# A change to a kernel

A Trainium2 kernel in Tile. Each change is traced through the code before it is run; then its result is given, and at the end why.

## The inputs

From the reference program:

~~~python
D_MODEL = 2048
BATCH = 1
SEQ = 256
DEPTH = 1
CHUNK = 64
N_MEM = 256
N_BRANCH = 3
D_CONV = D_MODEL // 2
CONV_WIDTH = 31
ATTN_HEAD_DIM = 64
D_ATTN = D_MODEL // 2
N_ATTN_HEADS = D_ATTN // ATTN_HEAD_DIM
LEFT_CHUNKS = 8
BAND = LEFT_CHUNKS + 1
MAX_REL = 256
N_MEM_HEADS = 4
D_MEM = D_MODEL // 2
MEM_HEAD_DIM = D_MEM // N_MEM_HEADS
D_FF = ((8 * D_MODEL // 3 + 255) // 256) * 256
FFN_CONV_WIDTH = 3
D_IN = 2 * D_CONV + 3 * D_ATTN + D_MEM + N_BRANCH * D_MODEL
SPLITS = (2 * D_CONV, 2 * D_CONV + 3 * D_ATTN, 2 * D_CONV + 3 * D_ATTN + D_MEM)
EPS = 1e-6
NEG_INF = -1e30
HEAD_DIM = 64
N_MIXERS = 4
HEADS_PER_MIXER = 8
GROUP_WIDTH = HEADS_PER_MIXER * HEAD_DIM
MIX_WIDTH = N_MIXERS * GROUP_WIDTH
N_HEADS_TOTAL = N_MIXERS * HEADS_PER_MIXER
SCALE = HEAD_DIM ** -0.5
REL_BUCKETS = 32
REL_MAX_DIST = 2048
DILATED_CONFIGS = ((128, 1), (512, 4), (2048, 16))
SWA_WINDOW = 128
SWA_KV_HEADS = 2
MOBA_BLOCK = 256
MOBA_TOPK = 3
NSA_KV_HEADS = 2
NSA_CMP_BLOCK = 32
def setup_inputs(seed=0):
    out = dict(first_inputs(seed))
    for name, value in second_inputs(seed + 1).items():
        if name != "x":
            out[name + "_2"] = value
    return out
def setup_inputs(seed=0):
    import zlib
    import numpy as np
    out = dict(_drawn_inputs(seed))
    spreads = {}
    factors = {'mem_norm_g': 7.987,
     'gate_b': 2.787,
     'conv_b': 2.804,
     'conv_ln_b': 5.496,
     'rel_bias': 4.691,
     'ffn_conv_b': 2.709,
     'norm1_g_2': 8.0,
     'norm2_g_2': 3.362,
     'nsa_pe_k_2': 8.0,
     'nsa_cmp_w1_k_2': 2.932,
     'nsa_cmp_w2_k_2': 2.779,
     'sinks_2': 64.0,
     'mix_norm_g_2': 8.0,
     'final_g_2': 7.968}
    for name, (base, spread) in spreads.items():
        noise = np.random.default_rng([zlib.crc32(name.encode()), seed]).standard_normal(out[name].shape)
        drawn = base * np.exp(spread * noise) if base else spread * noise
        out[name] = __import__('jax').numpy.asarray(drawn.astype(out[name].dtype))
    for name, factor in factors.items():
        out[name] = (out[name] * factor).astype(out[name].dtype)
    return out
~~~

## The kernel

This version passes the check below. Parts that the changes do not touch are left out, as marked.

~~~python
from collections import deque
from contextlib import ExitStack
import numpy as np
import concourse.bass as bass
import concourse.tile as tile
from concourse import mybir
from concourse.masks import make_identity
F32 = mybir.dt.float32
F32R = mybir.dt.float32r
AF = mybir.ActivationFunctionType
OP = mybir.AluOpType
AX = mybir.AxisListType
T = 256
D = 2048
NKT = D // 128
EPS = 1e-6
NEG = -1e30
# ... lines 18 to 26 left out
        self.before, self.after = before, after
        self.kk = max(1, 2048 // self.C)
        self.banks = None
class Kernel:
# ... lines 31 to 45 left out
        self.psum = ctx.enter_context(tc.tile_pool(name="psum", bufs=1, space=P))
        self.free_banks, self.bank_of = deque(range(8)), {}
        self.dram = ctx.enter_context(tc.tile_pool(name="dram", bufs=1, space=bass.MemoryType.DRAM))
        self.tmp = ctx.enter_context(tc.tile_pool(name="tmp", bufs=2))
# ... lines 50 to 62 left out
    def bank(self):
        b = self.free_banks.popleft()
        t = self.psum.tile([128, 512], F32, name=self.name("ps"), tag=f"ps{b}")
        self.bank_of[id(t)] = (b, t)
        return t
    def done(self, *ts):
        for t in ts:
            self.free_banks.append(self.bank_of.pop(id(t))[0])
# ... lines 71 to 89 left out
    def _load(self):
        src, n = self.loads[self.loaded]
        wt = self.U(ring=True)
# ... lines 93 to 98 left out
    def _split(self, c):
        n, off, width = c[:3]
        t, size = self.loads[n]
        wt = t[:, off:off + width]
# ... lines 103 to 117 left out
    def _mm(self, g, j, wh, wl):
        nc = self.nc
        first, last = j == 0, j == len(g.kts) - 1
# ... lines 121 to 126 left out
        for b in range(nb):
            ps = g.banks[b]
            if g.tm:
# ... lines 130 to 133 left out
                ts = slice(tt * 128, tt * 128 + 128)
# ... lines 135 to 173 left out
    def bg(self, q, fn):
        self.queues.setdefault(q, deque()).append(fn)
# ... lines 176 to 186 left out
    def flush(self, q, until=None):
        d = self.queues.get(q)
        while d and (until is None or until not in self.reached):
            d.popleft()()
# ... lines 191 to 196 left out
    def free(self, *ts):
        for t in ts:
            u, _, ring = self.unit_of.pop(id(t))
            (self.ring if ring else self.free_units).append(u)
            self.resize(0)
# ... lines 202 to 239 left out
        ps = self.bank()
# ... lines 241 to 249 left out
        st = {}
# ... lines 251 to 262 left out
    def small(self, shape, tag, bufs=2, dt=F32):
        return self.tmp.tile(shape, dt, name=self.name(tag), tag=tag, bufs=bufs)
    def rstd(self, ss, n, width):
        nc = self.nc
        r = self.small([128, 16], "rstd", 3)
        nc.scalar.activation(r[:, :width], ss, AF.Sqrt, bias=self.eps, scale=1.0 / n)
        nc.vector.reciprocal(r[:, :width], r[:, :width])
        return r
    def table(self, f):
        self.nc.scalar.activation(self.small([128, 1], "se", 4), self.eps, f)
    def to_fm(self, xs, kt, units, scale):
        nc = self.nc
        ps = self.bank()
# ... lines 276 to 289 left out
        for tt in range(2):
# ... lines 291 to 303 left out
    def load_norm(self, src, g, key):
        nc = self.nc
        st = {}
# ... lines 307 to 310 left out
        def norm(tt):
            x = st["x"][tt]
            sq = self.U()
            ss = self.small([128, 1], "ss", 4)
# ... lines 315 to 328 left out
    def copy(self, out, src, scale=None):
        self.turn = not getattr(self, "turn", False)
        if self.turn:
            if scale is None:
                self.nc.scalar.copy(out, src)
            else:
                self.nc.scalar.activation(out, src, AF.Identity, scale=scale)
        elif scale is None:
            self.nc.vector.tensor_copy(out, src)
        else:
            self.nc.vector.tensor_scalar(out, src, scale, None, op0=OP.mult)
    def out_to_fm(self, o, h, l, kt, scale=None, rev=True):
        nc = self.nc
        ps = self.bank()
# ... lines 343 to 360 left out
    def block1(self):
# ... lines 362 to 383 left out
        def square(n):
            sq = self.small([128, 512], "ev")
            c = n % 4 * 512
            nc.scalar.activation(sq, mem[n // 4][:, c:c + 512], AF.Square, accum_out=self.ss[:, n:n + 1])
        def mem_rstd():
            ss = self.small([128, 2], "ss2")
# ... lines 390 to 393 left out
        self.ss = self.ctile([128, 8], "ss0")
# ... lines 395 to 404 left out
        self.add(Gemm(wkv, mn, mk, cols=(0, 1024)))
# ... lines 406 to 437 left out
        def keep(key, scale=None, rev=False):
# ... lines 439 to 446 left out
        self.add(Gemm(wkv, mn2, mv, cols=(1024, 2048), tm=True, after=lambda: self.free_hl(self.mn)))
# ... lines 448 to 464 left out
        self.add(Gemm(w_in, xn, gt, cols=(1024, 2048)))
        self.add(Gemm(w_in, xn, a, cols=(0, 1024), after=after_a))
# ... lines 467 to 491 left out
                    self.bg("ev", lambda: nc.gpsimd.tensor_add(m, m, t))
# ... lines 493 to 497 left out
                        self.bg("ev", lambda: nc.vector.scalar_tensor_tensor(
                            l[:, s], m, 0.5, h[:, s].bitcast(F32), op0=OP.mult, op1=OP.subtract))
# ... lines 500 to 505 left out
        for order, (br, key, w, q) in enumerate(((1, "att", "w_attn_out", "attn"), (2, "mem", "w_mem_out", "attn"),
                                                 (0, "conv", "w_conv_out", "conv"))):
# ... lines 508 to 535 left out
        def after_o():
            self.free_hl(mhl)
            fm(1)
            ss = self.small([128, 2], "ss2")
            nc.vector.tensor_reduce(ss, self.ss.rearrange("p (t k) -> p t k", t=2), axis=AX.X, op=OP.add)
            r = self.rstd(ss, D, 2)
            def spread():
                rest = self.spread_tokens(r)
                def end():
# ... lines 545 to 554 left out
    def pipeline(self, q, items, lag, pad=0):
        end = max(n + (len(it) - 1) * lag for n, it in enumerate(items)) + 1
        for a in range(end):
            def go(a=a):
                for s in range(9, -1, -1):
                    n = a - s * lag
                    if 0 <= n < len(items) and s < len(items[n]):
                        items[n][s]()
            self.bg(q, go)
            for _ in range(pad):
                self.bg(q, lambda: None)
# ... lines 566 to 572 left out
    def head_stages(self, qf, kf, v, bias, G, n, sink=None, fin=None, last=False):
        nc = self.nc
        st = {}
        def scores():
# ... lines 577 to 586 left out
            for t, (s, bs) in enumerate(((slice(0, 128), slice(128, 256)), (slice(128, 384), slice(0, 256)))):
                nc.vector.tensor_tensor_reduce(p[:, s], sc[:, s], B[:, bs], op0=OP.add, op1=OP.max,
                                               scale=1.0, scalar=NEG, accum_out=mx[:, t:t + 1])
# ... lines 590 to 630 left out
        def done(G, grp):
            if grp == 0:
                self.H["att"] = [[self.U(F32R), self.U(F32R)]]
            h, l = self.H["att"][0]
            self.out_to_fm(G["o"], h, l, grp * 2)
# ... lines 636 to 713 left out
        st = {}
# ... lines 715 to 784 left out
    def ffn(self):
# ... lines 786 to 792 left out
        NB = (DFF + 1023) // 1024
# ... lines 794 to 808 left out
        def val(blk, nb):
            def evac(b, ps):
# ... lines 811 to 815 left out
                def go():
# ... lines 817 to 819 left out
                    if b == nb - 1:
                        self.free(u)
                self.bg("ev", go)
            return evac
        def gate(blk, nb):
            stages = [[] for _ in range(nb)]
            def evac(b, ps):
                if b == 0:
                    S["u"] = self.U()
                s = slice(b * 512, b * 512 + 512)
                u, L = S["u"], {}
                self.times(u[:, s], ps, self.Rh)
                def s0():
                    g = L["g"] = self.small([128, 512], "prob", 3)
                    conv(g, u[:, s], 44 + blk * 8 + b * 2)
                    if b == nb - 1:
                        self.free(u)
                def s1():
                    L["t"] = self.small([128, 512], "pts", 3)
                    nc.scalar.activation(L["t"], L["g"], AF.Tanh, scale=0.5)
                    nc.gpsimd.tensor_mul(L["g"], L["g"], S["val"][:, s])
                    if b == nb - 1:
                        self.free(S["val"])
                def s2():
# ... lines 844 to 846 left out
                    nc.scalar.activation(hid[blk][0][:, s], L["g"], AF.Copy, scale=0.5)
# ... lines 848 to 851 left out
                stages[b] = [s0, s1, s2, s3]
                if b == nb - 1:
                    self.pipeline("ev", stages, 1, 1)
                    self.bg("ev", lambda: self.reached.add(("hid", blk)))
            return evac
        def down(blk, cb):
            last = blk == NB - 1
            def evac(b, ps):
# ... lines 860 to 863 left out
                if last:
                    self.final1(tt, c)
            return evac
        def add_down(blk):
            kts = range(blk * 8, min(44, blk * 8 + 8))
            for cb in range(2):
                fin = None
                if cb == 1:
                    fin = lambda: (self.free(*hid[blk]), self.after_ffn() if blk == NB - 1 else None)
                def xh(j):
                    if j == 0:
                        self.flush("ev", ("hid", blk))
                    return self.xget([hid[blk]])(j)
                self.add(Gemm(wd, xh, down(blk, cb), kts=kts,
                              cols=(cb * 1024, cb * 1024 + 1024), tm=True, after=fin))
# ... lines 879 to 886 left out
    def prepare2(self):
# ... lines 888 to 890 left out
        self.mod = self.dram.tile([6, D], F32, name="mod", tag="mod")
        def vectors():
# ... lines 893 to 895 left out
            t = self.small([128, 16], "rstd", 3)
            nc.scalar.activation(t, self.col["c"], AF.Tanh, scale=0.5)
            nc.vector.scalar_tensor_tensor(self.col["c"], t, 1.0, self.col["c"], op0=OP.add, op1=OP.mult)
            nc.vector.tensor_scalar(self.col["c"], self.col["c"], 0.5, None, op0=OP.mult)
        def tables():
# ... lines 901 to 905 left out
            def rest():
                ps = self.bank()
# ... lines 908 to 917 left out
        def start(g):
            A[g] = self.U()
            nc.gpsimd.memset(A[g], 0.0)
            nc.gpsimd.dma_start(A[g][0:1, :], i["ada_b_2"][:, order[g] * D:order[g] * D + D])
        def use(g, kt, wt):
            if g == 0 and kt == 0:
                self.flush("norm", "c")
                start(0)
            a = A[g]
            nc.vector.scalar_tensor_tensor(a, wt, self.col["c"][:, kt:kt + 1], a, op0=OP.mult, op1=OP.add)
# ... lines 928 to 932 left out
        def total(g):
            a = A.pop(g)
            for k in range(4):
                ps = self.bank()
                s = slice(k * 512, k * 512 + 512)
                nc.tensor.matmul(ps[0:1, :], self.ones[:, 0:1], a[:, s], start=True, stop=True)
                nc.scalar.copy(a[0:1, s], ps[0:1, :])
                self.done(ps)
            nc.gpsimd.dma_start(self.mod[order[g]:order[g] + 1, :], a[0:1, :])
            self.free(a)
# ... lines 943 to 946 left out
        def second():
# ... lines 948 to 956 left out
            u = self.small([128, 16], "rstd", 3)
            nc.vector.tensor_reduce(u, t.rearrange("p (k e) -> p e k", e=16), axis=AX.X, op=OP.add)
            def rest():
                ps = self.bank()
                nc.tensor.matmul(ps[:, 0:16], self.ones, u, start=True, stop=True)
                nc.tensor.transpose(ps[0:16, 128:256], A2, self.ident)
                nc.scalar.copy(self.rc, ps[:, 0:16])
                v = self.small([128, 128], "ln")
                nc.scalar.copy(v[0:16, :], ps[0:16, 128:256])
# ... lines 966 to 974 left out
        for g in range(6):
            for kt in range(16):
                src = i["ada_w_2"][0, kt * 128:kt * 128 + 128, order[g] * D:order[g] * D + D]
                self.side.append((src, D, lambda wt, g=g, kt=kt: use(g, kt, wt)))
    def row(self, src):
        t = self.U()
        self.nc.gpsimd.dma_start(t, src.to_broadcast([128, D]) if len(src.shape) == 2 else src)
        return t
    def final1(self, tt, c):
        nc = self.nc
        if not hasattr(self, "hf"):
            self.flush("ada")
            self.flush("norm")
            self.fg = self.row(self.i["final_norm_g"].rearrange("(a n) -> a n", a=1))
            self.hf = [self.U(), self.U()]
            self.s2 = self.ctile([128, 16], "s2")
            self.xn, self.raw = self.hl_big(), []
        s, k = slice(c, c + 512), tt * 4 + c // 512
        o, f = self.h[tt][:, s], self.hf[tt][:, s]
        (nc.gpsimd if k in (4, 5, 6) else nc.vector).tensor_mul(f, o, self.fg[:, s])
        def squares():
            j1, j2 = self.small([128, 512], "ev"), self.small([128, 512], "ev")
            nc.scalar.activation(j1, o, AF.Square, accum_out=self.s2[:, k:k + 1])
            nc.scalar.activation(j2, f, AF.Square, accum_out=self.s2[:, 8 + k:9 + k])
        self.bg("ev", squares)
        def raw(kt):
            if kt % 8 == 0:
                self.raw.append(self.U())
            ps = self.bank()
# ... lines 1004 to 1007 left out
            for j in range(2):
                self.copy(self.low(kt + j), ps[:, j * 256:j * 256 + 256], self.col["A1"][:, kt + j:kt + j + 1])
# ... lines 1010 to 1015 left out
    def after_ffn(self):
# ... lines 1017 to 1020 left out
        self.flush("ev")
        self.flush("norm")
        ss = self.small([128, 4], "ss4")
        nc.vector.tensor_reduce(ss, self.s2.rearrange("p (t k) -> p t k", t=4), axis=AX.X, op=OP.add)
        v, z = ss[:, 0:2], ss[:, 2:4]
        w = self.small([128, 2], "ss2")
        nc.vector.tensor_scalar(ss, ss, 1.0 / D, None, op0=OP.mult)
# ... lines 1028 to 1031 left out
        r = self.small([128, 16], "rstd", 3)
        nc.scalar.activation(r[:, 0:4], ss, AF.Sqrt)
# ... lines 1034 to 1037 left out
        self.free(*self.h)
        self.free(self.fg)
        self.x = self.hf
        for tt in range(2):
            for c in range(0, D, 512):
                x = self.x[tt][:, c:c + 512]
                self.later("norm", 1, lambda tt=tt, x=x: nc.gpsimd.tensor_scalar(x, x, r[:, tt:tt + 1], None, op0=OP.mult))
        if "x1" in self.dbg:
            self.flush("norm")
            for tt in range(2):
                nc.sync.dma_start(self.dbg["x1"][tt * 128:tt * 128 + 128, :], self.x[tt])
    def parts1(self, kt):
# ... lines 1050 to 1054 left out
        for j in range(2):
            s = slice((kt + j) % 8 * 256, (kt + j) % 8 * 256 + 256)
# ... lines 1057 to 1060 left out
        if kt % 8 == 6:
            self.free(self.raw[kt // 8])
    def mixers(self):
# ... lines 1064 to 1071 left out
        def queries(o, ps):
            self.copy(self.rev(o), ps.rearrange("p (g t) -> p g t", t=128), 0.125)
        def twice(o, ps):
            for kv in range(2):
                for half in range(2):
                    self.copy(o[half * 64:half * 64 + 64, kv * 256:kv * 256 + 256], ps[kv * 64:kv * 64 + 64, :])
        def flip(o, src):
            n = src.shape[0]
            ps = self.bank()
            for tt in range(2):
                nc.tensor.transpose(ps[:, tt * n:tt * n + n], src[:, tt * 128:tt * 128 + 128], self.ident[:n, :n])
            self.copy(o, ps[:, :2 * n])
            self.done(ps)
        def d1(b, ps):
# ... lines 1086 to 1091 left out
            else:
                twice(k[:, 1024:1536], ps[:, 0:256])
                self.copy(q[:, 1024:1280], ps[:, 256:512])
        def d2(b, ps):
            q, k = unit("dq"), unit("dk")
            if b == 0:
                twice(k[:, 1536:2048], ps[:, 0:256])
                self.copy(q[:, 1280:1536], ps[:, 256:512])
            else:
                g = F["gfm"] = self.small([128, 256], "ln")
                self.copy(self.rev(g[0:24, :]), ps[0:24, 0:256].rearrange("p (g t) -> p g t", t=128))
        def gates():
            ps = self.bank()
# ... lines 1105 to 1108 left out
            nc.scalar.activation(g, ps[:, 0:48], AF.Tanh, scale=0.5)
# ... lines 1110 to 1117 left out
        def qk(key):
            def evac(b, ps):
# ... lines 1120 to 1122 left out
                else:
                    self.copy(o, ps)
            return evac
        def vals(off):
            def evac(b, ps):
                self.copy(unit("v")[:, off + b * 512:off + b * 512 + 512], ps)
            return evac
        def bqkv(b, ps):
# ... lines 1131 to 1133 left out
            else:
                twice(q[:, 1024:1536], ps[:, 0:256])
                self.copy(q[:, 1536:1792], ps[:, 256:512])
        def after_b():
# ... lines 1138 to 1140 left out
            self.mixer(1, lambda h: q[64 * (h % 2):64 * (h % 2) + 64, (h // 2) * 256:(h // 2) * 256 + 256],
                       lambda h: q[64 * (h % 2):64 * (h % 2) + 64, 1024 + (h // 4) * 256:1280 + (h // 4) * 256],
                       lambda h, t: gq(h // 4, t), lambda: self.free(q), sink=True)
# ... lines 1144 to 1152 left out
        self.add(Gemm(w, xn1, d1, cols=(3840, 4864)))
        self.every = 2
        self.add(Gemm(w, xn, d2, cols=(4864, 5144), after=after_d))
        self.add(Gemm(w, xn, qk("aq"), cols=(0, 1024)))
        self.add(Gemm(w, xn, vals(0), cols=(1024, 1536), tm=True,
                      after=lambda: plain(0, "aq", 0, lambda: self.free(F["aq"]))))
        self.add(Gemm(w, xn, qk("cq"), cols=(2304, 3328)))
        self.add(Gemm(w, xn, vals(1024), cols=(3328, 3840), tm=True,
                      after=lambda: plain(2, "cq", 1024, lambda: self.free(F["cq"], F["v"]))))
        self.add(Gemm(w, xn, bqkv, cols=(1536, 2304), after=after_b))
        assert not self.side
        mixed = self.mixed = {}
        def xo(j):
            mx = (3, 0, 2, 1)[j // 4]
            if j % 4 == 0:
                self.flush("attn", ("mixer", mx))
            h, l = mixed[mx]
            if j == 8 and part[0] == 1536:
                self.free(*self.pair0)
# ... lines 1172 to 1175 left out
        def rows():
            self.flush("ada")
            self.flush("norm")
            half(0)
            self.lg = self.bank()
# ... lines 1181 to 1187 left out
        def half(cb):
            M[cb] = self.U()
            for n, k in enumerate((2, 4)):
                nc.gpsimd.dma_start(M[cb][:, n * 1024:n * 1024 + 1024],
                                    self.mod[k:k + 1, cb * 1024:cb * 1024 + 1024].to_broadcast([128, 1024]))
        def evac_out(c0, w):
            def evac(b, ps):
# ... lines 1195 to 1197 left out
                s = slice(c0 + n, c0 + n + 512)
                o, m = self.x[tt][:, s], M[c0 // 1024]
                n = s.start % 1024
                t = self.small([128, 512], "ev")
# ... lines 1202 to 1204 left out
                def rest():
                    j = self.small([128, 512], "pts", 3)
                    nc.scalar.activation(j, o, AF.Square, accum_out=self.s2[:, k:k + 1])
# ... lines 1208 to 1212 left out
                if tt == 1 and s.stop == c0 + w:
                    for kt in range(c0 // 128, s.stop // 128, 2):
                        self.bg("out", lambda kt=kt: self.logits(kt))
                    if c0 == 0:
                        self.bg("out", lambda: (self.free(M[0]), sh2()))
# ... lines 1218 to 1220 left out
        def after_out():
            self.free(*self.pair)
            self.after_mix()
            self.free(M[1])
        wo = i["w_out_2"][0]
        for c0, c1 in ((0, 1024), (1024, 1536), (1536, D)):
            self.add(Gemm(wo, xo, evac_out(c0, c1 - c0), kts=kts, cols=(c0, c1), tm=True,
                          before=lambda c0=c0: begin(c0), after=after_out if c1 == D else None))
# ... lines 1229 to 1233 left out
    def mix_out(self, mx):
        nc, F = self.nc, self.F
        def norm():
            om = F["om", mx].rearrange("p (t c) -> p t c", t=4)
            ss = self.small([128, 2], "ss2")
            for tt in range(2):
                j = self.small([128, 512], "ev")
                nc.scalar.activation(j, om[:, tt, :], AF.Square, accum_out=ss[:, tt:tt + 1])
            r = self.rstd(ss, 512, 2)
            for tt in range(2):
                nc.vector.tensor_scalar(om[:, tt, :], om[:, tt, :], r[:, tt:tt + 1], None, op0=OP.mult)
        def out(j):
            if j == 0:
                first = mx in (3, 2)
                if first:
                    self.pair0 = getattr(self, "pair", None)
                    self.pair = (self.U(F32R), self.U(F32R))
                h, l = self.pair
# ... lines 1252 to 1255 left out
            self.out_to_fm(om[:, 0:2, j * 256:j * 256 + 256], h, l, j * 2,
                           scale=lambda k: self.col["mix_g"][:, mx * 4 + k:mx * 4 + k + 1])
            if j == 1:
                self.free(F["om", mx])
                self.reached.add(("mixer", mx))
        return [norm, lambda: None, lambda: out(0), lambda: out(1)]
    def mixer(self, mx, q, k, v, fin, sink=False):
# ... lines 1263 to 1265 left out
        for grp in range(2):
# ... lines 1267 to 1278 left out
            for n in range(4):
                h = grp * 4 + n
                items.append(self.head_stages(lambda h=h: q(h), lambda h=h: k(h), lambda t, h=h: v(h, t), bias, G, n,
                                              sink=self.sinks[:, h:h + 1] if sink else None,
                                              fin=fin1 if n == 3 else None, last=sink and h == 7))
# ... lines 1284 to 1286 left out
        self.pipeline("attn", items, 1 if sink else 2)
# ... lines 1288 to 1295 left out
    def nsa(self, F):
# ... lines 1297 to 1304 left out
        for kind, (ko, vo) in ((1, (1024, 1536)), (2, (1536, 1792))):
            for kv in range(2):
# ... lines 1307 to 1309 left out
                for n in range(4):
                    h = kv * 4 + n
                    b = slice((h % 2) * 64, (h % 2) * 64 + 64)
# ... lines 1313 to 1317 left out
        self.pipeline("attn", items, 2)
        def fin():
            self.flush("cmp")
            self.free(q, k)
# ... lines 1322 to 1324 left out
    def compressed(self, F):
        nc, i = self.nc, self.i
        st = {}
# ... lines 1328 to 1350 left out
        def hidden():
            ps = st["hid"] = self.bank()
            for n, key in enumerate("kv"):
# ... lines 1354 to 1356 left out
            x, u = self.small([128, 64], "gx", 1), self.small([128, 64], "gu", 1)
            x, u = x[:, 0:60], u[:, 0:60]
            nc.scalar.copy(x, ps[:, 0:60])
# ... lines 1360 to 1363 left out
            nc.scalar.activation(u, u, AF.Tanh, scale=0.7978845608028654)
# ... lines 1365 to 1374 left out
            self.free(st["w1v"])
        def second():
            ps = self.bank()
# ... lines 1378 to 1383 left out
            nc.scalar.activation(k[:, 0:30], ps[:, 0:30], AF.Copy, scale=0.5)
            vb = st["vb"] = st["w1k"][:, 0:512]
            nc.vector.memset(vb, 0.0)
            for kv in range(2):
                for h in range(4):
                    p = slice(h * 32, h * 32 + 32)
                    nc.scalar.activation(vb[p, kv * 256 + h * 64:kv * 256 + h * 64 + 64],
                                         ps[p, 64 + kv * 64:128 + kv * 64], AF.Copy, scale=0.5)
            self.done(ps)
        def scores():
            sc = [self.bank(), self.bank()]
            for half in range(2):
                b = slice(half * 64, half * 64 + 64)
# ... lines 1397 to 1413 left out
            nc.vector.tensor_reduce(m, s3, axis=AX.X, op=OP.max)
# ... lines 1415 to 1419 left out
            nc.vector.tensor_reduce(den, s3, axis=AX.X, op=OP.add)
# ... lines 1421 to 1425 left out
        def trans():
            pt = self.bank()
# ... lines 1428 to 1430 left out
            nc.scalar.copy(st["pt"], pt)
            self.done(pt)
        def values(kv):
            po = self.bank()
# ... lines 1435 to 1443 left out
        for f in (load, lambda: (blocks("k", 0), blocks("v", 512)), hidden, second, scores, trans,
                  lambda: values(0), lambda: (values(1), self.free(st["ws"], st["w1k"]))):
            bgc(f)
    def after_mix(self):
# ... lines 1448 to 1451 left out
        self.flush("out")
        ss = self.small([128, 2], "ss2")
        nc.vector.tensor_reduce(ss, self.s2[:, 0:8].rearrange("p (t k) -> p t k", t=2), axis=AX.X, op=OP.add)
        r = self.rstd(ss, D, 2)
        self.table(AF.Sigmoid)
        for tt in range(2):
# ... lines 1458 to 1460 left out
        nc.scalar.copy(t[0:16, :], self.lg[0:16, 0:256])
        self.done(self.lg)
        lg = self.bank()
        for tt in range(2):
# ... lines 1465 to 1467 left out
        for tt in range(2):
            e = slice(tt * 16, tt * 16 + 16)
# ... lines 1470 to 1472 left out
        for tt in range(2):
            h = self.h2[tt][:, 1024:D]
            nc.scalar.activation(h, h, AF.Copy, scale=r[:, tt:tt + 1])
            nc.gpsimd.tensor_add(h, h, self.sh2[:, 1024:D])
        self.free(self.sh2)
# ... lines 1478 to 1486 left out
        nc.vector.tensor_reduce(gs, p6, axis=AX.X, op=OP.max)
        eq, m = sm(32, "req"), sm(2, "rm")
        def pick(o, v, n, op=OP.is_equal):
            e = eq[:, 0:2 * n]
            nc.vector.tensor_reduce(m, v3(v, n), axis=AX.X, op=OP.max)
# ... lines 1492 to 1494 left out
            nc.vector.tensor_reduce(m, v3(e, n), axis=AX.X, op=OP.max)
# ... lines 1496 to 1504 left out
        rk = self.bank()
# ... lines 1506 to 1514 left out
        nc.vector.tensor_reduce(m, v3(comb, 16), axis=AX.X, op=OP.add)
        nc.vector.reciprocal(m, m)
        nc.vector.tensor_tensor(v3(comb, 16), v3(comb, 16), bc(m, 16), op=OP.mult)
        tot = self.bank()
        for tt in range(2):
            nc.tensor.matmul(tot[:, 0:16], self.ones, sel[:, tt * 16:tt * 16 + 16], start=tt == 0, stop=tt == 1)
        most = sm(1, "most")
        nc.vector.tensor_reduce(most, tot[:, 0:16], axis=AX.X, op=OP.max)
# ... lines 1523 to 1525 left out
        self.g2 = self.row(self.mod[5:6, :])
        self.resize(1)
        self.pool_share = 3
    def logits(self, kt):
        nc = self.nc
        ps = self.bank()
        t = self.small([128, 512], "prob", 3)
        for j in range(2):
            for tt in range(2):
                nc.tensor.transpose(ps[:, j * 256 + tt * 128:j * 256 + tt * 128 + 128],
                                    self.x[tt][:, (kt + j) * 128:(kt + j) * 128 + 128], self.ident)
        nc.scalar.copy(t, ps)
        self.done(ps)
        def mm():
            for j in range(2):
                nc.tensor.matmul(self.lg[0:16, 0:256], self.rw[:, (kt + j) * 16:(kt + j) * 16 + 16],
                                 t[:, j * 256:j * 256 + 256], start=kt + j == 0, stop=kt + j == NKT - 1)
        self.bg("out", mm)
    def slots(self, blk):
        t = self.small([128, 256], "slot", 2)
        S = [t[:, 0:128], t[:, 128:256]]
        for tt in range(2):
            e = tt * 16 + blk * 2
            self.nc.vector.tensor_tensor(S[tt].rearrange("p (e s) -> p e s", s=64),
                                         self.pos_[:, e:e + 2].unsqueeze(2).to_broadcast([128, 2, 64]),
                                         self.iota.unsqueeze(1).to_broadcast([128, 2, 64]), op=OP.is_equal)
        return S
    def gather(self, j, a, b):
        nc = self.nc
        ps, XG = self.bank(), self.XG
# ... lines 1556 to 1561 left out
        def move():
            o, p = XG[:, a:b, j:j + 2, :], ps[:, :2 * n].rearrange("p (j e s) -> p e j s", j=2, s=64)
            nc.scalar.copy(o[:, :, :, 0:64], p)
# ... lines 1565 to 1567 left out
    def experts(self):
        nc, i = self.nc, self.i
        E = {}
        def after(q, n, f):
            for _ in range(n):
                self.bg(q, lambda: None)
            self.bg(q, f)
        def gate_up(e):
            st = E[e] = {}
            def mm(key, j, wh, wl):
# ... lines 1578 to 1584 stand in the diff
                    for w in (wh, wl):
                        nc.tensor.matmul(st[key], x, w[:, n * 512:n * 512 + 512], start=j + n == 0 and w is wh,
# ... lines 1587 to 1592 stand in the diff
                    if key == "u":
                        after("gu", 0, lambda: hidden(e))
                        after("gu", 1, lambda: parts(e))
            for key, w in (("g", "exp_w_gate_2"), ("u", "exp_w_up_2")):
                src = i[w][0, e].rearrange("(j p) n -> p j n", p=128)
                for j in range(0, 16, 4):
                    self.add_load(src[:, j:j + 4, :], 2048)
                    for n in range(2):
                        self.add_chunk(n * 1024, 1024, lambda wh, wl, key=key, j=j + 2 * n: mm(key, j, wh, wl))
        def take(e, key):
            st = E[e]
            t = self.small([128, 512], "prob", 3)
            self.copy(t, st[key])
            self.done(st[key])
            st[key] = t
        def fold(e, key):
            st = E[e]
            if key == "g":
                st["f"] = self.bank()
            n = "gu".index(key) * 256
            for j in range(4):
# ... lines 1614 to 1624 stand in the diff
            return w
        def turned(e, w):
            pt = self.bank()
            for tt in range(2):
                nc.tensor.transpose(pt[:, tt * 128:tt * 128 + 128], w[:, tt * 128:tt * 128 + 128], self.ident)
            ct = E[e]["ct"] = self.small([128, 256], "ct")
            nc.scalar.copy(ct, pt[:, 0:256])
            self.done(pt)
        def hidden(e):
            st = E[e]
            ps = st["f"]
# ... lines 1636 to 1641 stand in the diff
        def parts(e):
            st = E[e]
            hl = st["hl"] = self.small([128, 512], "pts", 3, F32R)
            o = hl.rearrange("p (j c) -> p j c", j=4)
            h3 = st["hd"].rearrange("p (j c) -> p j c", j=4)
            nc.scalar.copy(o[:, :, 0:64], h3)
            nc.vector.tensor_sub(o[:, :, 64:128], h3, o[:, :, 0:64].bitcast(F32))
            self.reached.add(("hid", e))
        def down(e):
            src = i["exp_w_down_2"][0, e].rearrange("(p j) n -> p j n", j=4)
            def begin():
                st = E[e]
                self.flush("gu", ("hid", e))
                if e == 15:
                    self.fg = self.row(i["final_g_2"].rearrange("(a n) -> a n", a=1))
                st["o"] = {}
                if e % 2 == 0:
                    st["out"] = self.U()
            def mm(j, b, wh, wl):
                st = E[e]
                if j == 0:
                    st["o"][b] = self.bank()
# ... lines 1664 to 1670 stand in the diff
                t = E[e - e % 2]["out"][e % 2 * 64:e % 2 * 64 + 64, b * 512:b * 512 + 512]
                nc.scalar.copy(t, o[64:128, :])
                nc.vector.tensor_add(t, o[0:64, :], t)
                self.done(o)
            def rows(j, c, wh, wl):
                if j == 0 and c == 0:
                    begin()
                for n in range(2):
                    mm(j, c * 2 + n, wh[:, n * 512:n * 512 + 512], wl[:, n * 512:n * 512 + 512])
                if j == 3 and c == 1 and e % 2 == 1:
                    after("out", 3, lambda: None)
                    self.pipeline("out", [scatter(e - 1, tt, b) for tt in range(2) for b in range(4)], 1, 1)
            def columns(b, c, wh, wl):
                if b == 0 and c == 0:
                    begin()
# ... lines 1686 to 1692 stand in the diff
                    self.add_chunk(c * 1024, 1024,
                                   lambda wh, wl, n=n, c=c: (rows if e < 15 else columns)(n, c, wh, wl))
        def scatter(e, tt, b):
            s = slice(b * 512, b * 512 + 512)
            x = self.x[tt][:, s]
            st = {}
            def mm():
                ps = st["ps"] = self.bank()
                nc.tensor.matmul(ps, E[e]["ct"][:, tt * 128:tt * 128 + 128], E[e]["out"][:, s], start=True, stop=True)
                if tt == 1 and b == 3:
                    self.free(E[e]["out"])
            def mul():
                st["t"] = self.small([128, 512], "ev")
# ... lines 1706 to 1716 stand in the diff
            mv = {}
            def go(k):
                if k < 8:
                    mv[k] = self.gather(2 * k, a, b)
                if 1 <= k <= 8:
                    mv[k - 1]()
            for k in range(8):
                mm = self.chunks[n + k][3]
                def with_mm(wh, wl, mm=mm, k=k):
# ... lines 1726 to 1729 left out
                    mm(wh, wl)
# ... lines 1731 to 1737 left out
                gathered(n, 0, 1, True)
                gathered(n + 8, 1, 2, False)
            if e:
                n = len(self.chunks)
                down(e - 1)
                if e % 2 == 1 and e < 15:
                    gathered(n, 0, 2, False)
# ... lines 1745 to 1751 stand in the diff
        with self.tc.If(n > 64):
            over = self.small([128, 32], "raff", 1)
            nc.vector.tensor_scalar(over, self.pos_, 65.0, None, op0=OP.is_ge)
            nc.vector.tensor_mul(over, over, self.comb)
            cnt = self.small([128, 1], "most", 1)
            nc.vector.memset(cnt, 16.0)
            for kt in range(NKT):
                ps = self.bank()
# ... lines 1760 to 1762 left out
                nc.scalar.copy(hT[kt // 8][:, kt % 8 * 256:kt % 8 * 256 + 256], ps[:, 0:256])
                self.done(ps)
            def load(src):
                wt = wts.popleft()
                wts.append(wt)
                nc.sync.dma_start(wt.rearrange("p (j n) -> p j n", n=src.shape[2]), src)
                return wt
            with self.tc.For_i(0, 16, 1) as e:
# ... lines 1771 to 1777 left out
                nc.vector.tensor_reduce(c, eq.rearrange("p (t e) -> p t e", t=2), axis=AX.X, op=OP.add)
                nc.vector.tensor_scalar(cnt, cnt, -1.0, None, op0=OP.add)
                gu = {}
                for k in ("gate", "up"):
                    gu[k] = [self.bank() for _ in range(2)]
                    for j in range(0, NKT, 4):
                        wt = load(w[k][:, j:j + 4, :])
                        for a in range(4):
                            kt = j + a
                            for m in range(4):
                                nc.tensor.matmul(gu[k][m // 2][:, m % 2 * 256:m % 2 * 256 + 256],
                                                 wt[:, a * 512 + m * 128:a * 512 + m * 128 + 128],
                                                 hT[kt // 8][:, kt % 8 * 256:kt % 8 * 256 + 256],
                                                 start=kt == 0 and m % 2 == 0, stop=kt == NKT - 1, skip_group_check=True)
                for b in range(2):
                    t = self.small([128, 512], "ev")
                    o = hid[:, b * 512:b * 512 + 512]
                    nc.scalar.activation(t, gu["gate"][b], AF.Tanh, scale=0.5)
                    nc.vector.scalar_tensor_tensor(t, t, 1.0, gu["gate"][b], op0=OP.add, op1=OP.mult)
                    nc.vector.scalar_tensor_tensor(o, t, 0.5, gu["up"][b], op0=OP.mult, op1=OP.mult)
                    self.done(gu["gate"][b], gu["up"][b])
                for tt in range(2):
                    y = [self.bank() for _ in range(4)]
                    for m in range(4):
                        wt = load(w["down"][:, m:m + 1, :])
                        for b in range(4):
                            nc.tensor.matmul(y[b], hid[:, m * 256 + tt * 128:m * 256 + tt * 128 + 128],
                                             wt[:, b * 512:b * 512 + 512], start=m == 0, stop=m == 3)
                    for b in range(4):
                        t = self.small([128, 512], "ev")
                        s = slice(b * 512, b * 512 + 512)
                        nc.vector.tensor_mul(t, y[b], self.g2[:, s])
                        x = self.x[tt][:, s]
                        nc.vector.scalar_tensor_tensor(x, t, c[:, tt:tt + 1], x, op0=OP.mult, op1=OP.add)
                        self.done(y[b])
            for tt in range(2):
                for b in range(4):
                    t = self.small([128, 512], "ev")
                    nc.scalar.activation(t, self.x[tt][:, b * 512:b * 512 + 512], AF.Square,
                                         accum_out=self.s2[:, tt * 4 + b:tt * 4 + b + 1])
# ... lines 1818 to 1831 stand in the diff
    onehot = np.zeros((32, 384), np.float32)
    for c, x in enumerate(d):
        onehot[max(b for b, f in enumerate(first) if f <= max(x, 0)), c] = 1.0
    mask = np.zeros((32, 384), np.float32)
    mask[:, d < 0] = NEG
    times = ((d <= 128) * 1 + (d % 4 == 0) * 1 + (d % 16 == 0) * 1) * (d >= 0)
    mask[0:8] = np.where(times > 0, np.log(np.maximum(times, 1)), NEG)
# ... lines 1839 to 1846 left out
def body(tc, ins, out, dbg=None):
    with ExitStack() as ctx:
# ... lines 1849 to 1868 left out
        if "h1_in" in ins:
# ... lines 1870 to 1873 left out
            for src, n, use in k.side:
                wt = k.U()
                nc.sync.dma_start(wt, src)
                use(wt)
                k.free(wt)
            k.side = deque()
            k.flush("ada")
# ... lines 1881 to 1891 left out
def kernel(**inputs):
# ... lines 1893 to 1900 left out
    out = nc.dram_tensor("out_0_dram", [1, T, D], F32, kind="ExternalOutput").ap()
# ... lines 1902 to 1905 left out
~~~

## The check

Each version is built for the chip and then run in the instruction-level simulator with its race detector on. The run must end, and the outputs must be finite and agree with the reference within bounds. A version can fail by a data race, a semaphore race, a deadlock, NaN or inf, wrong values, a read of memory that it has not written, or a refusal by the build. The simulator fills memory that was never written with NaN and refuses most reads of bytes that still belong to an earlier tile. Tile gives a tile its slot at its first write; tiles of one tag take their slots in the order in which the code first writes them, while other ready work may be reordered; a deadlock over slots is found when the kernel is built.

## Change 1, to the kernel above

~~~diff
--- before.py
+++ after.py
@@ -1578,7 +1578,7 @@
                 if j == 0:
                     st[key] = self.bank()
                     if key == "g" and e % 2 == 0:
-                        wt = weights(e)
+                        wt = weights(e, e + 1)
                         after("gu", 3, lambda: turned(e, wt))
                 for n in range(2):
                     x = self.XG[:, e % 2, j + n, :]
@@ -1587,6 +1587,9 @@
                                          stop=j + n == 15 and w is wl)
                 if j == 0 and key == "g" and e % 2 == 1 and e < 15:
                     self.S = self.slots(e // 2 + 1)
+                if e == 15 and key == "u" and j == 8:
+                    wt = weights(e, e)
+                    after("gu", 3, lambda: turned(e, wt))
                 if j == 14:
                     after("gu", 0, lambda: take(e, key))
                     after("gu", 4, lambda: fold(e, key))
@@ -1614,11 +1617,11 @@
                 nc.tensor.matmul(st["f"][:, n + j * 64:n + j * 64 + 64],
                                  st[key].rearrange("s (p j) -> s j p", j=4)[:, j, :], self.fold2,
                                  start=True, stop=True)
-        def weights(e):
+        def weights(*pair):
             w = self.small([128, 256], "bias", 3)
             for tt in range(2):
-                for n in range(2):
-                    k = tt * 16 + e + n
+                for n, e in enumerate(pair):
+                    k = tt * 16 + e
                     nc.vector.tensor_scalar(w[:, tt * 128 + n * 64:tt * 128 + n * 64 + 64], self.iota,
                                             self.pos_[:, k:k + 1], self.comb[:, k:k + 1],
                                             op0=OP.is_equal, op1=OP.mult)
@@ -1636,6 +1639,8 @@
             t = self.small([128, 256], "ln")
             hd = st["hd"] = self.small([128, 256], "bias", 3)
             nc.scalar.activation(t, ps[:, 0:256], AF.Tanh, scale=0.5)
+            if e == 15:
+                self.table(AF.Sqrt)
             nc.vector.scalar_tensor_tensor(t, t, 1.0, ps[:, 0:256], op0=OP.add, op1=OP.mult)
             nc.vector.scalar_tensor_tensor(hd, t, 0.5, ps[:, 256:512], op0=OP.mult, op1=OP.mult)
             self.done(ps)
@@ -1664,7 +1669,7 @@
                 for w in (wh, wl):
                     nc.tensor.matmul(st["o"][b], st["hl"][:, j * 128:j * 128 + 128], w,
                                      start=j == 0 and w is wh, stop=j == 3 and w is wl)
-                if j == 3:
+                if j == 3 and e < 15:
                     self.bg("out", lambda: give(b))
             def give(b):
                 o = E[e]["o"][b]
@@ -1686,7 +1691,36 @@
                 for n in range(2):
                     mm(c * 2 + n, b, wh[:, n * 512:n * 512 + 512], wl[:, n * 512:n * 512 + 512])
                 if c == 1:
-                    self.pipeline("out", [scatter(e - 1, tt, b) for tt in range(2)], 1)
+                    for f in last(b):
+                        self.bg(f"end{b}", f)
+            def last(b):
+                s = slice(b * 512, b * 512 + 512)
+                x = [self.x[tt][:, s] for tt in range(2)]
+                ps, t = [None] * 2, [None] * 2
+                def take():
+                    t[0] = self.small([128, 512], "prob", 3)
+                    nc.scalar.copy(t[0], E[e]["o"][b])
+                    self.done(E[e]["o"][b])
+                def sums():
+                    for tt in range(2):
+                        ts = slice(tt * 128, tt * 128 + 128)
+                        ps[tt] = self.bank()
+                        nc.tensor.matmul(ps[tt], E[e - 1]["ct"][0:64, ts], E[e - 1]["out"][0:64, s], start=True, stop=False)
+                        nc.tensor.matmul(ps[tt], E[e]["ct"][:, ts], t[0], start=False, stop=True)
+                    for tt in range(2):
+                        t[tt] = self.small([128, 512], "ev")
+                        nc.vector.tensor_mul(t[tt], ps[tt], self.g2[:, s])
+                    self.done(*ps)
+                    if b == 3:
+                        self.free(E[e - 1]["out"])
+                def adds():
+                    for tt in range(2):
+                        (nc.vector if b == 3 or tt else nc.gpsimd).tensor_add(x[tt], x[tt], t[tt])
+                def squares():
+                    for tt in range(2):
+                        j = self.small([128, 512], "pts", 3)
+                        nc.scalar.activation(j, x[tt], AF.Square, accum_out=self.s2[:, tt * 4 + b:tt * 4 + b + 1])
+                return take, sums, adds, squares
             for n in range(4):
                 self.add_load(src[:, n:n + 1, :] if e < 15 else src[:, :, n * 512:n * 512 + 512], 2048)
                 for c in range(2):
@@ -1706,11 +1740,8 @@
                 nc.vector.tensor_mul(st["t"], st["ps"], self.g2[:, s])
                 self.done(st["ps"])
             def add():
-                (nc.vector if e == 14 and b % 2 else nc.gpsimd).tensor_add(x, x, st["t"])
-            def square():
-                j = self.small([128, 512], "pts", 3)
-                nc.scalar.activation(j, x, AF.Square, accum_out=self.s2[:, tt * 4 + b:tt * 4 + b + 1])
-            return [mm, mul, add] + ([square] if e == 14 else [])
+                nc.gpsimd.tensor_add(x, x, st["t"])
+            return [mm, mul, add]
         def new_block():
             self.XG = self.big.tile([128, 2, 16, 128], F32R, name=self.name("xg"), tag="big")
         def gathered(n, a, b, lead):
@@ -1745,7 +1776,8 @@
         down(15)
     def overflow(self):
         nc, i = self.nc, self.i
-        self.flush("out")
+        for q in ("out", "end0", "end1", "end2", "end3"):
+            self.flush(q)
         n = nc.values_load(self.most[0:1, 0:1], min_val=0, max_val=T)
         self.resize(-len(self.ring))
         hT, hid, wts = [self.U(), self.U()], self.U(), deque(self.U() for _ in range(3))
@@ -1818,14 +1850,18 @@
         self.free(*hT, hid, *wts)
     def finish(self):
         nc, i = self.nc, self.i
-        for tt in range(2):
-            x, ss = self.x[tt], self.small([128, 1], "ss", 4)
-            nc.vector.tensor_reduce(ss, self.s2[:, tt * 4:tt * 4 + 4], axis=AX.X, op=OP.add)
-            r = self.rstd(ss, D, 1)
-            for c in range(0, D, 1024):
-                s = slice(c, c + 1024)
-                nc.vector.scalar_tensor_tensor(x[:, s], x[:, s], r[:, 0:1], self.fg[:, s], op0=OP.mult, op1=OP.mult)
-                nc.sync.dma_start(self.out[tt * 128:tt * 128 + 128, s], x[:, s])
+        ss = self.small([128, 2], "ss2")
+        nc.vector.tensor_reduce(ss, self.s2[:, 0:8].rearrange("p (t k) -> p t k", t=2), axis=AX.X, op=OP.add)
+        r = self.rstd(ss, D, 2)
+        for tt, c, n in ((0, 0, 1024), (0, 1024, 512), (0, 1536, 512), (1, 0, 1024), (1, 1024, 1024)):
+            s = slice(c, c + n)
+            x, k = self.x[tt][:, s], r[:, tt:tt + 1]
+            if tt == 0 and c == 1024:
+                nc.scalar.activation(x, x, AF.Copy, scale=k)
+                nc.gpsimd.tensor_mul(x, x, self.fg[:, s])
+            else:
+                nc.vector.scalar_tensor_tensor(x, x, k, self.fg[:, s], op0=OP.mult, op1=OP.mult)
+            nc.sync.dma_start(self.out[tt * 128:tt * 128 + 128, s], x)
 def constants():
     d = 255 - np.arange(384)
     first = [0, 1, 2, 3, 4, 5, 6, 7, 8, 9, 10, 11, 12, 13, 14, 15, 16, 22, 30, 40, 54, 73, 99, 134, 182, 246]
~~~

### Trace

1. The hunks in order.
   - `mm`: `weights(e, e + 1)`. A new `weights(15, 15)` is called at u, j == 8, and a `turned` is queued on "gu" (tags "bias" with 3 slots, "ct" with 2, and one bank).
   - `weights(*pair)`: k is built from the pair.
   - `hidden`: `self.table(AF.Sqrt)` at e == 15 (tag "se").
   - down's `mm`: no `give` for 15.
   - `columns`/`last`: stages take, sums, adds and squares on queues end0 to end3 (tags "prob", "ev", "pts"; banks; s2).
   - `scatter`: its e == 14 cases go.
   - `overflow`: flushes five queues.
   - `finish`: one [128, 2] sum, five pieces, an ACT/Pool path for one of them.

2. `weights`. For e = 14, k = tt*16 + 14 and tt*16 + 15, as before. For (15, 15) both 64-column halves hold expert 15. After `turned`, ct15 rows 0..63 and 64..127 carry the same weights. The loop variable `e` is local to `weights`. `wt` is local to each call of `mm`, so the queued lambda of e = 14 is not altered.

3. Arithmetic of `last`. `hl` puts the high part in columns 0..63 and the remainder in 64..127, so o15 rows 0..63 and 64..127 are two partial sums. The old `give` added them. Now ct15 with K = 128 contracts over both with equal weights, giving the same sum. Expert 14 uses `ct[0:64]` and `out[0:64]`. `give` for e = 14 writes `e % 2 * 64` = 0..63, exactly those rows. Rows 64..127 of that `out` are now unwritten; does anything read them? The readers were scatter(14), whose call is removed, and the `tensor_add` in `give` for 15, which is no longer queued.

4. PSUM group. The first matmul has start=True over [128, 512], the second start=False over the same 128 partitions and 512 columns, one 2 KiB bank. Its written bits are set by the first. Operands are F32 in SBUF; `take` evacuates o15 first. `t[0]` is rebound only after the matmuls of both tt are traced, so the second matmul of each group reads the "prob" tile.

5. Does `give(14, b)` come before `sums(b)` in program order? The pump's lines (176 to 186) are left out. Taking one pop per queue per chunk, number the chunks from gate_up(15) = 0; down(14) is 16..23, down(15) is 24..31. "out" after down(13) holds give2 and give3 (0, 1), four no-ops (2..5), then 10 `go` with pads (6..25). Gives of 14 are queued at 22 and 23 and popped at 26, 27, 28, 29. `columns` queues end0 at 25, end1 at 27, end2 at 29, end3 at 31; `sums` pops at 26, 28, 30, and later. Only b = 0 coincides, at 26. "out" was created as a queue long before end0, so a pump in creation order runs `give(0)` first. The margin is zero for b = 0, and the printed lines do not show the pump order. In the tail flush "out" goes first. This stays the first open risk.

6. "ct" slots. The tiles go ct12, ct14, ct15, so ct15 takes the slot of ct12. "gu" at chunk 12 is fold(g), three no-ops, turned: `turned` runs at 16. On the same count, scatter(12) mm 6 and mm 7 are traced at 18 and 20, after the first write of ct15. Can this lock? The copy into ct15 waits for mm 5..7. Before chunk 16's pump the held banks are f, u, o0, o1 and scatter's bank of item 4 (B4). Free: F1, F2, F3. `turned` takes F1 and returns it last. go5 frees B4 and takes F2. Chunk 17 gives o2 = F3, o3 = F1, so o3's matmuls wait for the ct15 copy. mm 6 takes B4, mm 7 the u bank. Neither needs F1: B4 waits for mul 4, the u bank for take(u) into "prob".

7. So the ct15 copy waits on mm 6 and mm 7, which wait on nothing behind F1. In traced PE order o3's matmuls stand ahead of mm 6. The question is closed only as long as the scheduler passes over them; a strictly ordered PE would lock. The pump rate again decides whether the overlap exists.

8. Bank counts. At chunk 17 held: f, u, F2 and o0..o3 = 7, one free, so `popleft` succeeds. At 26: o14 b1..b3, o15 b1 and two from `sums`, 6 in all. At the tail, even with the end queues unpopped, four o15 banks plus two fit.

9. "gu" order: turned 16, take 17, fold 22, hidden 23, parts by begin's flush at 24. `turned` sits ahead of parts, so `E[15]["ct"]` exists before any `sums`. "bias" tiles (w14, hd14, w15, hd15) have their earlier users finished.

10. `self.free(E[14]["out"])` runs in sums of b == 3. Are other columns' reads traced already? end3 is queued at 31; end0 to end2 were queued by 29 and are flushed first. The release is once only, since scatter(14) is gone. `self.fg` is allocated in begin as before.

11. `adds`: DVE or Pool on SBUF only; `tensor_mul` takes one PSUM input. `squares` fills s2 column tt*4 + b, all eight of 0..7, after `adds` of the same b. The overflow block rewrites these eight after its own additions. All five flushes precede it.

12. `finish`. `(t k)` with t = 2 gives 4 columns per token half, matching the old slices. `rstd(ss, D, 2)` fills r[:, 0:2]. Pieces: 1024 + 512 + 512 and 1024 + 1024 cover both rows. The ACT Copy with a [128, 1] scale, then Pool multiply by fg, equals the fused form; both are SBUF. `tt == 0 and c == 1024` picks one piece. The table call in `hidden` follows the Tanh and only preloads a set; its output is unused.

13. Weighing. Arithmetic, shapes, bank counts and the final scaling hold. Two timing matters remain: `give(0)` against `sums(0)` at chunk 26, where a reversed order would read unwritten rows, and the third "ct" tile, where a lock needs a PE order that the allocator does not impose. The riskiest new access is `E[e - 1]["out"][0:64, s]`, closed by the count of step 5 and the age of queue "out". The forecast is a pass, with deadlock over "ct" the main alternative.

Verdict before the run: it passes the check (chance of passing: 72 in 100).

### Result

The version deadlocked.

~~~text
DeadlockException: Deadlock detected!
Tile ct3278_25662 (needed by I-25663, InstTensorCopy from kernel.py::1634) is waiting for a slot of tag 'ct' of pool 'tmp' (bufs=2); all of that tag's slots are held by ct3066_24718, ct3192_25283.
Tile ps3285_25685 (needed by I-25686, InstMatmult from kernel.py::1735) is waiting for a slot of tag 'ps4' of pool 'psum' (bufs=1); all of that tag's slots are held by ps3277_25659.
If the tiles on a line above must be live at the same time, raise bufs= for their tag or give some of them another tag.
  line 1938, in kernel: with tile.TileContext(nc) as tc:
~~~

## Trying a fix

The message closes a ring. Its first line is the copy in `turned` for expert 15: `ct3278` waits for one of two "ct" slots, held by `ct3066` (pair 12) and `ct3192` (pair 14). Its second line is the matmul in `scatter` of pair 12: `ps3285` waits for `ps4`, held by `ps3277`, the `pt` of that same `turned`. The copy must read `pt` before `ps4` is free, yet needs pair 12's slot, which this matmul still reads. Step 6 ruled that bank out wrongly. The change's extra `turned` at `j == 8` set it off. The third tile needs a slot without pending scatters. Tag "slot" has two of equal shape; the last `slots` call is at expert 13, and its gathers end in `down(12)`. That costs no space, unlike `bufs=3`.

~~~diff
--- before.py
+++ after.py
@@ -1631,5 +1631,5 @@
             for tt in range(2):
                 nc.tensor.transpose(pt[:, tt * 128:tt * 128 + 128], w[:, tt * 128:tt * 128 + 128], self.ident)
-            ct = E[e]["ct"] = self.small([128, 256], "ct")
+            ct = E[e]["ct"] = self.small([128, 256], "slot" if e == 15 else "ct")
             nc.scalar.copy(ct, pt[:, 0:256])
             self.done(pt)
~~~

The copy for expert 15 now waits only for an old "slot" tile whose gathers precede this block, so it frees `ps4` and the scatter of pair 12 can proceed. Shape, dtype and slot count stay the same, so the space total does not grow. What remains is a second fault hidden so far: the order of `give(0)` against `sums(0)`, or another ring over banks or "ev". The trace counts speak against both; a pass is likely. Chance of passing: 83 in 100.

The patched version passed the check.

The run confirms that `ct15` in a "slot" tile breaks the ring. It does not prove the trace's pacing by itself, and the patched version was not run on a chip. The patch cures the fault for the check and gives up no part of the change. That no left-out line uses tag "slot" is a guess of the try. The order of `give(0)` and `sums(0)` still rests on the left-out pump lines.

## Why change 1 failed

The rule is the builder's: a tile gets its slot at its first write, and a slot is free again only after all its accessors. `self.done(pt)` returns only the bank number while the code is traced. A matmul traced later can therefore draw that bank while its own "ct" operand still holds the slot that the copy out of `pt` awaits.

Before the change only even experts made a "ct" tile, so each took the slot of the pair two before it, whose scatters were by the trace's count already traced.

On a chip. The build stops while the instructions are being ordered, so no program exists and nothing reaches a chip.

The trace in hindsight. Step 6 asked the right question and gave the wrong answer: "mm 6 takes B4, mm 7 the u bank. Neither needs F1". That came from a count of one pop per queue per chunk with "gu" popped before "out", and no printed line supports either. With "out" popped first, as step 5 supposed for a pump in creation order, the same count gives mm 6 the bank of `pt`.

Step 7 then said that mm 6 and mm 7 "wait on nothing behind F1" and relied on reordering. Reordering cannot help when the waiting matmul is itself a reader that must finish before the slot is free.

The printed code showed the risk without exact pacing. There are two "ct" slots, `turned(15)` runs before the last `scatter(12, ...)` matmuls are traced by the trace's own count, and `done` puts `pt`'s bank back in a FIFO of eight, from which those same matmuls may draw it.

Step 13's claim that a lock needs a particular PE order is false too. The other open risk, `give(0)` against `sums(0)`, has the same lines in the patched version, which passed.

To carry over. When a change adds a live tile to a tag with few slots, find all accessors of the tile whose slot it takes. Check whether any of them can need a PSUM bank, or any other slot, that is released only after the new tile is written.
